# A change to a kernel

A Trainium2 kernel in Tile. Each change is traced through the code before it is run; then its result is given, and at the end why.

## The inputs

From the reference program:

~~~python
D_MODEL = 1024
BATCH = 1
SEQ = 1024
DEPTH = 1
DEC_BATCH = 1
DEC_SEQ = 32
PAST_LEN = 1024
CHUNK = 64
N_HEADS = 8
HEAD_DIM = 64
D_ATTN = N_HEADS * HEAD_DIM
D_CONV = D_MODEL // 2
CONV_WIDTH = 31
D_FF = ((8 * D_MODEL // 3 + 255) // 256) * 256
Q_BLOCK = 128
RMS_EPS = 1e-6
LN_EPS = 1e-5
NEG = -1e30
D_IN = 2 * D_CONV + 3 * D_ATTN + N_HEADS + 2 * D_MODEL
kernel_name = "hybrid_conformer_fox_stream_step"
_drawn_inputs = setup_inputs
def setup_inputs(seed: int = 0) -> dict:
    key = jax.random.key(seed)
    ks = jax.random.split(key, 24)
    L = DEPTH
    def nrm(k, shape, scale):
        return jax.random.normal(k, shape, jnp.float32) * scale
    return {
        "x_prompt": nrm(ks[0], (BATCH, SEQ, D_MODEL), 1.0),
        "x_sample": nrm(ks[1], (DEC_BATCH, DEC_SEQ, D_MODEL), 1.0),
        "cache_k": nrm(ks[2], (L, DEC_BATCH, PAST_LEN, N_HEADS, HEAD_DIM), 1.0),
        "cache_v": nrm(ks[3], (L, DEC_BATCH, PAST_LEN, N_HEADS, HEAD_DIM), 1.0),
        "cache_logf": jax.nn.log_sigmoid(nrm(ks[4], (L, DEC_BATCH, PAST_LEN, N_HEADS), 1.0) + 3.0),
        "state_conv": nrm(ks[5], (L, DEC_BATCH, CONV_WIDTH - 1, D_CONV), 1.0),
        "norm_mix_g": 1.0 + nrm(ks[6], (L, D_MODEL), 0.02),
        "w_in": nrm(ks[7], (L, D_MODEL, D_IN), D_MODEL ** -0.5),
        "b_f": jax.random.uniform(ks[8], (L, N_HEADS), jnp.float32, 1.0, 5.0),
        "w_dw": nrm(ks[9], (L, CONV_WIDTH, D_CONV), CONV_WIDTH ** -0.5),
        "b_dw": nrm(ks[10], (L, D_CONV), 0.02),
        "ln_g": 1.0 + nrm(ks[11], (L, D_CONV), 0.02),
        "ln_b": nrm(ks[12], (L, D_CONV), 0.02),
        "w_conv_pw": nrm(ks[13], (L, D_CONV, D_MODEL), D_CONV ** -0.5),
        "w_attn_o": nrm(ks[14], (L, D_ATTN, D_MODEL), D_ATTN ** -0.5),
        "w_out": nrm(ks[15], (L, D_MODEL, D_MODEL), D_MODEL ** -0.5),
        "norm_ffn_g": 1.0 + nrm(ks[16], (L, D_MODEL), 0.02),
        "w_gate": nrm(ks[17], (L, D_MODEL, D_FF), D_MODEL ** -0.5),
        "w_up": nrm(ks[18], (L, D_MODEL, D_FF), D_MODEL ** -0.5),
        "w_down": nrm(ks[19], (L, D_FF, D_MODEL), D_FF ** -0.5),
        "final_norm_g": 1.0 + nrm(ks[20], (D_MODEL,), 0.02),
    }
def setup_inputs(seed=0):
    import zlib
    import numpy as np
    out = dict(_drawn_inputs(seed))
    spreads = {}
    factors = {'cache_logf': 3.483,
     'b_dw': 4.112,
     'ln_g': 6.708,
     'ln_b': 8.0,
     'norm_ffn_g': 4.089,
     'final_norm_g': 2.942}
    for name, (base, spread) in spreads.items():
        noise = np.random.default_rng([zlib.crc32(name.encode()), seed]).standard_normal(out[name].shape)
        drawn = base * np.exp(spread * noise) if base else spread * noise
        out[name] = __import__('jax').numpy.asarray(drawn.astype(out[name].dtype))
    for name, factor in factors.items():
        out[name] = (out[name] * factor).astype(out[name].dtype)
    return out
~~~

## The kernel

This version passes the check below. Parts that the changes do not touch are left out, as marked.

~~~python
from collections import deque
from contextlib import ExitStack
import concourse.bass as bass
import concourse.tile as tile
from concourse import mybir
from concourse.masks import make_identity
F32 = mybir.dt.float32
FR = mybir.dt.float32r
AF = mybir.ActivationFunctionType
ALU = mybir.AluOpType
PSUM = bass.MemoryType.PSUM
DRAM = bass.MemoryType.DRAM
P = 128
NP = 1024
NS = 32
T = NP + NS
NCH = 3
CH = T // NCH
TT = (128, 128, 96)
KD = 8
H = 8
DC = 512
NFF = 22
W_Q, W_K, W_V, W_F, W_GC, W_GA = 1024, 1536, 2048, 2560, 2568, 3592
HIST = 30
FF_PARTS = (4, 5, 5, 5, 3)
CW = 264
# ... lines 28 to 39 left out
ROW_RATE, OUT_RATE = 0.45, 0.8
LAG = 4
SIG = 13
WARM = 20
A_SUMS = {1: ((0, 0), (1, 1), ALU.add), 2: ((1, 0), (1, 1), ALU.add), 3: ((0, 0),), 4: ((1, 1),),
          5: ((0, 0), (0, 1), ALU.add), 6: ((1, 0), (0, 0), ALU.subtract), 7: ((0, 1), (1, 1), ALU.subtract)}
B_SUMS = {1: ((0, 0), (1, 1), ALU.add), 2: ((0, 0),), 3: ((0, 1), (1, 1), ALU.subtract),
          4: ((1, 0), (0, 0), ALU.subtract), 5: ((1, 1),), 6: ((0, 0), (0, 1), ALU.add), 7: ((1, 0), (1, 1), ALU.add)}
# ... lines 48 to 54 stand in the diff
def f32(ap):
    return ap.bitcast(F32)
class Plan:
    def __init__(self, slack):
        self.pe = self.act = self.dve = 0.0
        self.s_free, self.t_free = 0.0, [0.0, 0.0]
        self.slack = slack
    def on_pe(self, t):
# ... lines 63 to 76 left out
class Thread:
    def __init__(self, gen):
        self.gen, self.at, self.alive = gen, 0.0, True
    def run(self, now):
        if not self.alive or (self.at is not None and self.at > now):
            return False
        try:
            before = self.at
            self.at = next(self.gen)
            return not (before is None and self.at is None)
# ... lines 87 to 89 left out
class Stream:
# ... lines 91 to 93 left out
    def step(self):
# ... lines 95 to 102 left out
    def tick(self):
        self.credit += self.rate
        while self.alive and self.credit >= 1.0:
            self.credit -= 1.0
            self.step()
class Builder:
    def __init__(self, ctx, tc, I, O):
        self.tc, self.nc, self.I, self.O = tc, tc.nc, I, O
        pool = lambda **kw: ctx.enter_context(tc.tile_pool(**kw))
        self.const = pool(name="const", bufs=1)
        self.sp = pool(name="small", bufs=4)
        self.dram = pool(name="scratch", bufs=1, space=DRAM)
        self.rawp = pool(name="raws", bufs=2, side="right")
# ... lines 116 to 124 stand in the diff
        self.po = pool(name="pso", bufs=1, space=PSUM)
        self.n = 0
        self.streams = []
        self.tasks = deque()
        self.clock = 0
        self.plan = Plan(SLACK)
        self.threads = []
    def name(self, s):
        self.n += 1
        return f"{s}{self.n}"
    def U(self, shape, dt=F32, s="u"):
        return self.up.tile([P] + list(shape), dt, tag="u", name=self.name(s))
    def C(self, dt=F32, s="c"):
        return self.cp.tile([P, CH], dt, tag="c", name=self.name(s))
    def raw_tile(self, k):
        return self.rawp.tile([P, KD, P], F32, tag="raw", name=self.name("raw"))[:, 0:k, :]
    def w_tile(self, s, k):
        return self.wtp.tile([P, KD, P], FR, tag="w", name=self.name(s))[:, 0:k, :]
# ... lines 143 to 146 left out
    def K1(self, shape, s):
        return self.const2.tile([P] + shape[1:], F32, tag=s, name=s)
# ... lines 149 to 156 left out
    def tick(self):
        self.clock += 1
        self.plan.on_pe(0.6)
        if self.tasks and self.tasks[0][0] <= self.clock:
            self.tasks.popleft()[1]()
# ... lines 162 to 168 left out
    def drain_threads(self):
        while self.threads:
            self.run_threads()
            known = [t.at for t in self.threads if t.at is not None]
            if self.threads:
                self.plan.pe = max(self.plan.pe + 0.1, min(known, default=0.0))
    def task(self, fn, delay=2):
        self.tasks.append((self.clock + delay, fn))
    def drain_tasks(self):
        while self.tasks:
            self.tasks.popleft()[1]()
    def drain_one(self, s):
        while s.alive:
            s.step()
# ... lines 183 to 185 left out
    def split(self, src, hi, lo, lo_engine=None, hi_engine=None):
        nc = self.nc
        if hi_engine is None:
            nc.scalar.copy(hi, src)
        else:
            hi_engine.tensor_copy(hi, src)
        (lo_engine or nc.gpsimd).tensor_tensor(lo, src, f32(hi), ALU.subtract)
# ... lines 193 to 218 left out
    def constant_loads(self):
        self.col, at = {}, 0
        for nm, n in (("norm_mix_g", 8), ("norm_ffn_g", 8), ("ln_g", 4), ("ln_b", 4), ("b_dw", 4)):
            self.col[nm] = at, n
            at += n
        self.nrows = at
        self.rows = {}
        self.row_load("norm_mix_g", self.nc.scalar)
    def row_load(self, nm, engine):
        n = self.col[nm][1]
        self.rows[nm] = self.C(s="row")[:, 0:P]
        engine.dma_start(self.rows[nm][0:n], self.I[nm].rearrange("o (k p) -> (o k) p", p=P))
    def late_loads(self):
        nc, I = self.nc, self.I
        for nm in list(self.col)[1:]:
            self.row_load(nm, nc.sync)
        self.dwr = self.U([DC], s="dwr")
        nc.sync.dma_start(self.dwr[0:31], I["w_dw"][0])
        self.st = self.U([DC], s="st")
        nc.sync.dma_start(self.st[0:HIST], I["state_conv"][0, 0])
        self.bf = self.S([P, H])
        nc.sync.dma_start(self.bf, I["b_f"].to_broadcast([P, H]))
        self.wfr = self.U([KD, H], s="wfr")
        nc.sync.dma_start(self.wfr, I["w_in"][0].rearrange("(k p) n -> p k n", p=P)[:, :, W_F:W_F + H])
        self.lf = self.U([17, H], s="lf")
        nc.sync.dma_start(self.lf[:, 8:16, :], I["cache_logf"][0, 0].rearrange("(t p) h -> p t h", p=P))
    def constants(self):
        nc, I = self.nc, self.I
# ... lines 247 to 261 left out
        for _ in range(WARM):
            self.transpose(t[:, 0:P], self.ident, P)
    def vectors(self, names):
        nc = self.nc
        t = self.pst()
        for nm in names:
            o, n = self.col[nm]
            self.transpose(t[:, o:o + n], self.rows.pop(nm)[0:n], n)
        o, e = self.col[names[0]][0], sum(self.col[names[-1]])
        nc.vector.tensor_copy(self.vec[:, o:e], t[:, o:e])
    def late_constants(self):
        nc = self.nc
        self.vectors(list(self.col)[1:])
        self.lnb2 = self.K([P, 4], "lnb2")
        at = self.col["ln_b"][0]
        nc.vector.tensor_scalar(self.lnb2, self.vec[:, at:at + 4], 0.5, None, op0=ALU.mult)
# ... lines 278 to 289 left out
        wf = self.wf = self.U([KD, 2 * H], FR, "wf")
        nc.scalar.copy(wf[:, :, 0:H], self.wfr)
# ... lines 292 to 296 left out
    def jobs(self):
        I = self.I
        w_in = I["w_in"][0].rearrange("(k p) n -> p k n", p=P)
        L = []
        win = lambda o: L.append((w_in[:, :, o:o + P], KD))
# ... lines 302 to 305 left out
        gates = [(s, j) for s in range(2) for j in range(8)]
        self.early, self.late = gates[:16 - LATE], gates[16 - LATE:]
        gate = lambda s, j: win((W_GC, W_GA)[s] + P * j)
        for s, j in self.early:
            gate(s, j)
        for p in range(4):
            win(W_V + P * p)
            win(W_Q + P * p)
# ... lines 314 to 323 stand in the diff
    def w_load(self, i, unit=False):
        if i < len(self.L) and i not in self.raw:
            src, k = self.L[i]
            r = self.U([k, P], s="raw") if unit else self.raw_tile(k)
            self.nc.sync.dma_start(r, src)
            self.raw[i] = r
    def w_split(self, i, unit=False, lo_engine=None, hi_engine=None):
        if i >= len(self.L) or i in self.w:
            return
        self.w_load(i)
        k = self.L[i][1]
        if unit:
            hi, lo = self.U([k, P], FR, "whi"), self.U([k, P], FR, "wlo")
        else:
            hi, lo = self.w_tile("whi", k), self.w_tile("wlo", k)
        with self.tc.high_priority(300):
            self.split(self.raw[i], hi, lo, lo_engine or self.w_engine, hi_engine)
        self.plan.on_act(self.plan.pe, 1.0)
        self.w[i] = (hi, lo)
    def products(self, ps, w, rhs, c, ks, n=CH, cols=None):
        nc = self.nc
        hi, lo = w
        m, total = 0, 3 * len(ks)
        for k in ks:
            xh, xl = rhs(k, c)
            for a, b in ((hi, xh), (hi, xl), (lo, xh)):
                lhs = a[:, k, :] if cols is None else a[:, cols, :]
# ... lines 351 to 354 left out
    def dense(self, rhs, evac, unit_next=False):
        i = self.at
        self.at += 1
# ... lines 358 to 361 left out
        for c in range(NCH):
            ps = self.psd()
            self.products(ps, self.w[i], rhs, c, range(self.L[i][1]))
            evac(c, ps[:, :CH])
        del self.w[i], self.raw[i]
    def dense_group(self, n, rhs, evacs, before=lambda c: None):
        i0 = self.at
        self.at += n
        ks = range(self.L[i0][1])
# ... lines 371 to 380 left out
        for i in range(i0, i0 + n):
            del self.w[i], self.raw[i]
    def load_x(self, c, after=lambda r: None):
        nc, I = self.nc, self.I
        tiles = []
        for r, n in enumerate(TT):
            t0 = CH * c + P * r
            x = self.U([NP], s="x")
            e = min(t0 + n, NP)
            nc.sync.dma_start(x[0:e - t0], I["x_prompt"][0, t0:e])
            if e < t0 + n:
                nc.sync.dma_start(x[e - t0:n], I["x_sample"][0])
            tiles.append(x)
            after(r)
        return tiles
    def x_stats(self, c, xs):
# ... lines 397 to 399 left out
        for r, n in enumerate(TT):
            junk = self.U([NP], s="junk")
# ... lines 402 to 411 left out
        for r, n in enumerate(TT):
# ... lines 413 to 415 left out
        for r, n in enumerate(TT):
# ... lines 417 to 426 left out
    def x_transposed(self, c, k, xs, t=None):
        t = t or self.x_bank(k)
        for r, n in enumerate(TT):
            self.transpose(t[:, P * r:P * r + n], xs[r][:n, P * k:P * k + P], n)
        return t[:, :CH]
    def x_feature(self, c, k, xs):
# ... lines 433 to 435 left out
        raw = self.C(s="xT")
        nc.scalar.copy(raw, t)
        nc.sync.dma_start(self.xT[k, :, CH * c:CH * c + CH], raw)
        yield
        yield from self.normed(c, k, raw, nc.vector if k % 2 == 0 else nc.gpsimd)
    def normed(self, c, k, x, lo_engine):
        xf = self.C(s="xf")
        self.nc.vector.scalar_tensor_tensor(xf, x, self.g("norm_mix_g", k), self.rbc[c], op0=ALU.mult, op1=ALU.mult)
        hi, lo = self.C(FR, "xh"), self.C(FR, "xl")
        self.nc.scalar.copy(hi, xf)
# ... lines 446 to 448 left out
    def x_scaled(self, c, k, xs, t):
        nc = self.nc
        if callable(t):
            t = self.x_transposed(c, k, xs, t())
        yield
        hi, lo = self.C(FR, "xh"), self.C(FR, "xl")
        g = self.g("norm_mix_g", k)
        nc.scalar.activation(hi, t, AF.Copy, scale=g)
        raw = self.C(s="xT")
        nc.scalar.copy(raw, t)
        nc.vector.scalar_tensor_tensor(lo, raw, g, f32(hi), op0=ALU.mult, op1=ALU.subtract)
        self.xn[k, c] = (hi, lo)
        nc.sync.dma_start(self.xT[k, :, CH * c:CH * c + CH], raw)
    def first_products(self, xs):
# ... lines 463 to 466 left out
        def products(i, k):
            hi, lo = self.w[i]
            xh, xl = self.xn[k, 0]
            for m, (a, b) in enumerate(((hi, xh), (lo, xh), (hi, xl))):
                nc.tensor.matmul(ps[i][:, :CH], a[:, k, :], b, start=(k + m == 0), stop=(k == 7 and m == 2))
        def step(c, n=1):
            for _ in range(n):
                next(stats[c], None)
        step(0)
        for i in range(2):
            self.w[i] = self.U([KD, P], FR, "whi"), self.U([KD, P], FR, "wlo")
        def split_half(i, s, *engines):
            self.split(*(x[:, 4 * s:4 * s + 4, :] for x in (self.raw[i],) + self.w[i]), *engines)
        split_half(0, 0, nc.vector)
        self.vectors(["norm_mix_g"])
        ts = [self.x_bank(k) for k in range(4)]
        for r, n in enumerate(TT):
            for k in range(4):
                self.transpose(ts[k][:, P * r:P * r + n], xs[0][r][:n, P * k:P * k + P], n)
            if r == 1:
                step(0)
        for k in range(4):
            features[k] = self.x_scaled(0, k, xs[0], ts[k][:, :CH])
            next(features[k])
        for k in range(4, KD):
            features[k] = self.x_scaled(0, k, xs[0], lambda k=k: self.psd() if k == 4 else self.x_bank(k - 5))
        next(features[4])
        for k in range(KD):
# ... lines 495 to 501 left out
            if k + 5 < KD:
# ... lines 503 to 505 left out
        step(0)
        self.w_split(2, True, nc.gpsimd)
        step(0)
        step(1)
        step(0)
        step(1, 2)
# ... lines 512 to 577 left out
    def prep(self, c, xs):
        for _ in self.stats[c]:
            yield
        todo = [self.x_feature(c, k, xs) for k in range(KD)]
        for k in range(KD + 3):
            for i in (k, k - 1, k - 2, k - 3):
                if 0 <= i < KD:
                    next(todo[i], None)
            if c == 1 and k in (0, 1, 3, 6):
                next(self.stats[2])
            yield
# ... lines 589 to 619 left out
        for src, dst in ((lambda t: self.cut[:, t, :], self.O["conv_prompt"]),
                         (lambda t: self.cus[:, t, NS:], self.O["conv_sample"])):
# ... lines 622 to 628 left out
    def sample_conv(self):
        nc = self.nc
        acc = self.accs = self.C(s="accs")[:, 0:P].rearrange("p (t n) -> p t n", n=NS)
        for t in range(4):
            x = self.U([31, NS], s="taps")
            at = self.cus[:, t, :]
# ... lines 635 to 657 left out
        self.accs = None
        self.cu = None
    def norm_conv(self):
        nc, acc, plan = self.nc, self.acc, self.plan
        self.acc = None
        cs = lambda c: slice(CH * c, CH * c + CH)
# ... lines 664 to 673 left out
        for c in range(NCH):
            yield max(plan.ready(e), plan.t_next())
            ps, at = summed(a, c)
# ... lines 677 to 690 left out
        for c in range(NCH):
            yield max(plan.ready(e), plan.t_next())
            ps, at = summed(a, c)
# ... lines 694 to 730 left out
    def forget_products(self):
        nc, I = self.nc, self.I
# ... lines 733 to 745 left out
    def forget(self):
# ... lines 747 to 753 left out
        ws = self.U([9, 16 + 4 * H], s="ws")
# ... lines 755 to 768 left out
        s2 = a
# ... lines 770 to 779 left out
        for _ in range(3):
# ... lines 781 to 809 left out
    def evac_v(self, p, c, ps):
# ... lines 811 to 819 left out
        def part(s):
# ... lines 821 to 823 left out
            ts = slice(4 * s, 4 * s + 4)
            nc.scalar.copy(vt[:, ts, :], t.rearrange("p (a b) -> p a b", b=P))
            for hh in range(2):
                src = vt[:, ts, 64 * hh:64 * hh + 64]
# ... lines 828 to 838 left out
    def evac_k(self, p, c, ps):
# ... lines 840 to 845 left out
        cs = slice(CH * c, CH * c + n)
# ... lines 847 to 877 left out
        hi, lo = self.C(FR, "qh"), self.C(FR, "ql")
        nc.scalar.activation(hi, ps, AF.Copy, scale=-0.125)
# ... lines 880 to 886 left out
    def q_load(self, p, hh, half):
        q = self.U([2, 512], FR, "q")
        src = self.qd[p, :, 64 * hh:64 * hh + 64, 512 * half:512 * half + 512].rearrange("a p n -> p a n")
# ... lines 890 to 892 left out
    def attention(self):
# ... lines 894 to 897 left out
        def prep(n):
            p, hh, g = items[n]
            h = 2 * p + hh
            if g == 0:
                ckb[p, hh] = self.U([NP], s="ckb")
                nc.sync.dma_start(ckb[p, hh], self.cT[0, h:h + 1, 0:NP].to_broadcast([P, NP]))
            if g % 2 == 0:
                qt[p, hh, g // 2] = self.q_load(p, hh, g // 2)
# ... lines 906 to 965 left out
        def finish(n, o):
# ... lines 967 to 973 left out
            if (hh, g) == (1, 3):
                nc.sync.dma_start(self.od[p, :, 0:NP], osb.pop(p))
                self.k.pop(p)
                self.v.pop(p)
# ... lines 978 to 980 left out
        def score_thread():
            for n in range(N):
# ... lines 983 to 985 left out
                for i in (n, n + 1):
                    if i < N and i not in loaded and self.ready.get(items[i][0]):
                        prep(i)
# ... lines 989 to 1002 left out
        def transpose_thread():
            for n in range(N):
# ... lines 1005 to 1018 left out
                lt.pop((n, 0)), lt.pop((n, 1)), crel.pop(n)
                done["t"] += 1
        def value_thread():
            for n in range(N):
# ... lines 1023 to 1025 left out
                for j in range(g + 1):
# ... lines 1027 to 1029 left out
                    values(n, j, pts.pop((n, j)), o)
# ... lines 1031 to 1040 left out
    def sample_attention(self, u):
        nc, I = self.nc, self.I
        cols = slice(256 * u, 256 * u + 256)
        ck = I["cache_k"][0, 0].rearrange("t h d -> t (h d)").rearrange("(a p) c -> p a c", p=P)[:, :, cols]
        cv = I["cache_v"][0, 0].rearrange("t h d -> t (h d)").rearrange("(a p) c -> p a c", p=P)[:, :, cols]
        kr, vr = [], []
        for i in range(2):
            kr.append(self.U([8, P], s="kr"))
# ... lines 1049 to 1056 left out
        for i in range(4):
            r = slice(32 * i, 32 * i + 32)
            nc.gpsimd.affine_select(l[r, NP:T], l[r, NP:T], pattern=[[-1, NS]], compare_op=ALU.is_ge, fill=BIG, base=0,
# ... lines 1060 to 1064 left out
        for i in range(2):
            kT.append(self.U([NP], s="kT"))
            for s in range(2):
# ... lines 1068 to 1071 left out
                nc.scalar.copy(kT[i][:, 512 * s:512 * s + 512], t)
                plan.t_used(plan.on_act(plan.on_pe(0.44), 0.5))
            vr.append(self.U([8, P], s="vr"))
# ... lines 1075 to 1078 left out
        s2 = self.pst()
        for i in range(2):
            r = slice(64 * i, 64 * i + 64)
# ... lines 1082 to 1085 left out
            nc.tensor.matmul(s2[r, 0:NS], q, self.ksf[:, 2 * u + i, :], start=True, stop=True)
        m1, m2, z = self.S([P, 1]), self.S([P, 1]), self.S([P, 1])
        nc.vector.tensor_tensor_reduce(l[:, 0:NP], s, l[:, 0:NP], 1.0, 3e38, ALU.add, ALU.min, m1)
        nc.vector.tensor_tensor_reduce(l[:, NP:T], s2[:, 0:NS], l[:, NP:T], 1.0, m1, ALU.add, ALU.min, m2)
# ... lines 1090 to 1096 left out
        for a in range(2):
# ... lines 1098 to 1101 left out
            nc.scalar.copy(pT[:, 4 * a:4 * a + 4, :], t.rearrange("p (a b) -> p a b", b=P))
# ... lines 1103 to 1106 left out
        self.transpose(t[0:NS, 0:P], l[:, NP:T], P)
        nc.scalar.copy(pT2[0:NS], t[0:NS, 0:P])
        plan.t_used(plan.on_act(plan.on_pe(0.1), 0.3))
        yield max(plan.ready(max(plan.t_free)), vr_at)
        for i in range(2):
# ... lines 1112 to 1114 left out
            r = slice(64 * i, 64 * i + 64)
# ... lines 1116 to 1118 left out
            for hh in range(2):
                b = slice(64 * hh, 64 * hh + 64)
# ... lines 1121 to 1127 left out
    def gates(self, blocks):
        nc = self.nc
        for s, j in blocks:
            def evac(c, ps):
                x = self.C(s="gate")
                if (s, j) in self.late:
                    nc.scalar.copy(x, ps)
                else:
                    nc.scalar.activation(x, ps, AF.Sigmoid)
                nc.sync.dma_start(self.gd[s, j, :, CH * c:CH * c + CH], x)
                if (s, j) == self.late[-3] and c < 2:
                    g = self.U([T], s="g")
                    nc.sync.dma_start(g, self.gd[0, c])
                    self.loaded[c] = [g[:, CH * i:CH * i + CH] for i in range(NCH)]
                if (s, j) == self.late[-1]:
                    self.conv_operand(c)
            self.dense(self.rx, evac)
    def gate_load(self, s, j, c):
        x = self.C(s="gate")
        self.nc.sync.dma_start(x, self.gd[s, j, :, CH * c:CH * c + CH])
        return x
    def conv_operand(self, c):
        nc = self.nc
        for k in range(KD):
            del self.xn[k, c]
        for t in range(4):
            self.cc[t, c] = self.C(FR, "cch"), self.C(FR, "ccl")
            for i, x in enumerate(self.cc[t, c]):
                nc.sync.dma_start(f32(x), self.ccd[t, i, :, CH * c:CH * c + CH])
    def mixers(self, region):
        nc = self.nc
        rc = lambda k, c: self.cc[k, c]
        loaded = self.loaded
        def gated(j):
            for i in (j, j + 1):
                if i < 8 and i not in loaded:
                    loaded[i] = [self.gate_load(0, i, c) for c in range(NCH)]
# ... lines 1165 to 1171 stand in the diff
            self.dense(rc, gated(j))
        self.cc.clear()
        self.drain_threads()
        region.close()
    def pools(self):
        self.phase.close()
        self.phase = ExitStack()
        return lambda **kw: self.phase.enter_context(self.tc.tile_pool(reuse_waits="tile", **kw))
    def tokens_in_pairs(self):
        pool = self.pools()
        self.pa, self.pb = pool(name="first", bufs=N_A), pool(name="second", bufs=N_B)
        self.tp = pool(name="passing", bufs=N_D)
        self.wx = pool(name="weights2", bufs=N_WX)
        self.rawx = pool(name="raws2", bufs=2)
        self.sums = pool(name="sums", bufs=2)
        self.pd = pool(name="psd2", bufs=7, space=PSUM)
        self.pt = pool(name="pst2", bufs=1, space=PSUM)
        I = self.I
# ... lines 1190 to 1198 stand in the diff
    def Q(self, pool, dt=F32, s="q"):
        return pool.tile([P, 4, CW], dt, tag="q", name=self.name(s))
    def D(self, s="d"):
        return self.tp.tile([P, 2, CW], F32, tag="d", name=self.name(s))
    def start_queue(self, queue, slots):
        self.queue, self.slots, self.raws, self.taken, self.begun = queue, slots, {}, 0, 0
    def fetch(self, ahead):
        while self.begun < min(self.taken + ahead, len(self.queue)):
            i, src = self.begun, self.queue[self.begun]
            k = src.shape[1]
            r = self.raw_in_turn(i % self.slots if i >= 4 else 0, k)
            self.nc.sync.dma_start(r, src)
            self.raws[i] = r
            self.begun += 1
    def raw_in_turn(self, i, k):
        if i < 2:
            return self.raw_tile(k)
        return self.rawx.tile([P, KD, P], F32, tag="raw", name=self.name("rawx"))[:, 0:k, :]
    def take(self):
        self.fetch(1)
        r = self.raws.pop(self.taken)
        self.taken += 1
        return r
    def block(self, later=False):
        r = self.take()
        k = r.shape[1]
        if k <= 4:
            t = self.w_tile("whl", KD)
            hi, lo = t[:, 0:k, :], t[:, 4:4 + k, :]
        else:
            hi, lo = self.w_tile("whi", k), self.w_tile("wlo", k)
        self.nc.scalar.copy(hi, r)
        low = lambda engine: engine.tensor_tensor(lo, r, f32(hi), ALU.subtract)
        if later:
            return (hi, lo), low
        low(self.nc.gpsimd)
        return hi, lo
    def block_products(self, ps, w, rhs, n):
        hi, lo = w
        m, total = 0, 3 * hi.shape[1]
        for k in range(hi.shape[1]):
            xh, xl = rhs(k)
            for a, b in ((hi, xh), (hi, xl), (lo, xh)):
                self.nc.tensor.matmul(ps[:, :n], a[:, k, :], b, start=(m == 0), stop=(m == total - 1))
                m += 1
    def attn_out(self):
# ... lines 1245 to 1258 stand in the diff
            x = o.pop(0)
            if c == 3:
# ... lines 1261 to 1268 stand in the diff
            self.block_products(ps, w, lambda k: (oh[c][0][:, k, :], oh[c][1][:, k, :]), CW)
            nc.vector.tensor_mul(g[:, c, :], ps[:, :CW], g[:, c, :])
        def sums(j, g, m, p):
            if j % 2 == 0:
                mx[p, j // 2] = self.Q(self.pb, FR, "mh"), self.Q(self.pb, FR, "ml")
            cs = slice(2 * p, 2 * p + 2)
            x = g[:, cs, :]
            nc.vector.tensor_add(x, x, m[:, cs, :])
            b = 2 * (j % 2)
            hi, lo = (t[:, b:b + 2, :] for t in mx[p, j // 2])
            nc.scalar.copy(hi, x)
            lows.append(lambda: nc.vector.tensor_tensor(lo, x, f32(hi), ALU.subtract))
        def low():
            while lows:
# ... lines 1283 to 1294 stand in the diff
                products(j, ws[j], gm[j][0], c)
                if c % 2:
                    sums(j, *gm[j], c // 2)
            low()
            if c < 2:
                split_o(c + 2)
            if c == 2:
                nxt = loads(3)
                self.fetch(3)
                w = self.block()
        ws, gm = None, None
        for j in range(3, 8):
            (g, m), wj = nxt, w
# ... lines 1308 to 1316 stand in the diff
                    sums(j, g, m, c // 2)
            g = m = None
        low()
        self.mx = mx
        return w
    def out_proj(self, w):
        nc = self.nc
        xts, accs = [], []
        work = None
        self.z = [{}, {}]
        def xt_load(p, j):
            xts.append(self.D("xt"))
            o = 2 * CW * p
            nc.sync.dma_start(xts[-1].rearrange("p c n -> p (c n)"), self.xT[j, :, o:o + 2 * CW])
        def sum_squares():
            if len(accs) == 2:
                x = accs.pop()
                nc.vector.tensor_add(accs[0], accs[0], x)
# ... lines 1335 to 1345 stand in the diff
            if n + 1 < len(order):
                xt_load(*order[n + 1])
            wj, xt = w, xts.pop(0)
            w, low = self.block(True) if n + 1 < len(order) else (None, None)
            sq = self.D("sq")
            for c in range(2):
                if j % 4 == 0:
                    h[j // 4, c] = self.Q((self.pa, self.pb)[p], s="h")
                ps = self.psd()
                self.block_products(ps, wj, lambda k: (x[:, 2 * (k % 2) + c, :] for x in self.mx[p, k // 2]), CW)
                x = h[j // 4, c][:, j % 4, :]
                nc.vector.tensor_add(x, ps[:, :CW], xt[:, c, :])
                o = CW * (2 * p + c)
                nc.sync.dma_start(self.hd[j, :, o:o + CW], x)
                nc.scalar.activation(sq[:, c, :], x, AF.Square)
                if c == 0:
# ... lines 1362 to 1372 stand in the diff
            if j == 7:
                for k in range(4):
# ... lines 1375 to 1384 stand in the diff
        for c, t in enumerate((self.pst(), self.psd())):
            nc.tensor.matmul(t[:, :CW], self.ones, acc[:, c, :], start=True, stop=True)
            nc.scalar.activation(r[:, c, :], t[:, :CW], AF.Ln, bias=self.eps_rms, scale=1.0 / 1024)
            nc.scalar.activation(a[:, c, :], t[:, :CW], AF.Identity, bias=self.eps_rms, scale=1.0 / 1024)
        acc = None
        nc.scalar.activation(r, r, AF.Exp, scale=-0.5)
        nc.vector.scalar_tensor_tensor(a, a, -0.5, r, op0=ALU.mult, op1=ALU.mult)
# ... lines 1392 to 1395 left out
        left = {q: sum(q in B_SUMS[i] for i in order) for q in h}
        normed = set()
        low = None
        pool = (self.pa, self.pb)[p]
        for i in order:
# ... lines 1401 to 1409 left out
            if len(normed) == 4:
                r = None
            x = h[terms[0]]
            if len(terms) > 1:
                x = self.Q(self.pb, s="sum")
                nc.vector.tensor_tensor(x, h[terms[0]], h[terms[1]], terms[2])
            for q in terms[:2]:
# ... lines 1417 to 1427 stand in the diff
        self.low_part(p, pool, *low)
    def low_part(self, p, pool, i, x, hi):
# ... lines 1430 to 1435 stand in the diff
        def prep(steps):
            for step in steps.split():
                at = int(step[1])
                i = ORDER[at]
                terms = A_SUMS[i]
# ... lines 1441 to 1454 stand in the diff
    def seven_products(self, w, p, between):
        nc = self.nc
        banks = {}
        t, s, y = self.D("t"), self.D("t"), self.D("y")
        t1, t2, t5 = t[:, 0, :], t[:, 1, :], s[:, 0, :]
        y0, y1 = y[:, 0, :], y[:, 1, :]
        copies = {1: t1, 5: t5, 2: t2}
        add = lambda out, a, b, op=ALU.add: nc.vector.tensor_tensor(out, a, b, op)
        for i in ORDER:
            b = BANK[i]
            first = b not in banks
            if first:
                banks[b] = self.psd()[:, :CW]
            hi, lo = w[i]
            zh, zl = self.z[p][i]
            for k in range(4):
                for m, (x, z) in enumerate(((hi, zh), (hi, zl), (lo, zh))):
                    nc.tensor.matmul(banks[b], x[:, k, :], z[:, k, :], start=first and k == m == 0,
                                     stop=i not in copies and k == 3 and m == 2, skip_group_check=True)
            between()
            if i in copies:
                nc.scalar.copy(copies[i], banks[b])
# ... lines 1477 to 1490 left out
                nc.vector.tensor_mul(y0, banks["c"], y0)
        return y
    def unit_load(self, f):
        out = []
        for i, src in enumerate(self.units[f]):
            r = self.raw_in_turn(2 * self.turn + i, KD)
            self.nc.sync.dma_start(r, src)
# ... lines 1498 to 1515 stand in the diff
                    nonlocal w, step
                    if prep and step in steps:
                        w = prep(steps[step])
                    step += 1
                    if n < 2 and p == 0 and n + step > 2:
                        for _ in range(1 + (n + step > 3)):
                            next(work, None)
                if n == p == 1:
                    for _ in work:
                        pass
                y = self.seven_products(cur, p, between)
                o = 2 * CW * p
                queue = nc.scalar if n == NFF else nc.sync
                queue.dma_start(self.hidd[f, :, o:o + 2 * CW], y.rearrange("p c n -> p (c n)"))
                y = None
            if n + 3 < len(order):
                raws.append(self.unit_load(order[n + 3]))
            cur = prep = None
        self.z = w = None
    def ffn_down(self, region):
        nc = self.nc
        pool = self.pools()
        first = pool(name="hidden", bufs=3 * FF_PARTS[0])
        self.up = pool(name="units2", bufs=34 - 3 * FF_PARTS[0])
        self.pd = pool(name="psd3", bufs=4, space=PSUM)
        self.pS = pool(name="pss3", bufs=1, space=PSUM)
        self.pt = pool(name="pst3", bufs=2, space=PSUM)
        wd = self.I["w_down"][0].rearrange("(k p) n -> p k n", p=P)
# ... lines 1544 to 1551 left out
        self.fetch(2)
        w = self.block()
        def hidden(f0, part):
            nf = FF_PARTS[part]
            pool = self.up if part % 2 else first
            new = lambda pool, dt, s: pool.tile([P, T], dt, tag="u", name=self.name(s))
            out = [(new(pool, FR, "hh"), new(pool, FR, "hl")) for _ in range(nf)]
            xs = [new(self.up if part else first, F32, "hid") for _ in range(nf)]
            chunks = [slice(CH * c, CH * c + CH) for c in range(NCH)]
            for cs in chunks if f0 == 1 else (slice(0, T),):
                for f, x in enumerate(xs):
                    nc.sync.dma_start(x[:, cs], self.hidd[(f0 + f) % NFF, :, cs])
            for cs in chunks:
                for x, (hi, lo) in zip(xs, out):
                    self.split(x[:, cs], hi[:, cs], lo[:, cs], nc.vector)
            return out
        hid = hidden(f0, 0)
        for part, nf in enumerate(FF_PARTS):
# ... lines 1570 to 1575 left out
            for j in range(KD):
                if part == 0:
                    h = self.U([T], s="h")
                    nc.sync.dma_start(h, self.hd[j])
                    self.h.append(h)
                h, wj = self.h[j], w
                self.fetch(2)
                if j < KD - 1 or part + 2 < len(FF_PARTS):
                    w = self.block()
# ... lines 1585 to 1592 left out
    def last_part(self, nf, rh):
        nc, I = self.nc, self.I
        ws = []
        for f in range(nf):
            r = self.take()
            hi, lo = self.U([KD, P], FR, "whi"), self.U([KD, P], FR, "wlo")
            self.split(r, hi, lo)
            ws.append((hi, lo))
        self.gf = self.U([NP], s="gf")
        nc.sync.dma_start(self.gf, I["final_norm_g"].rearrange("(o n) -> o n", o=1).to_broadcast([P, NP]))
        self.npair = 0
        ht = []
        for c in range(NCH - 1):
            for j in range(KD):
                ps = self.psd()
                m = 0
                for f in range(nf):
                    xh, xl = rh(f, c)
                    hi, lo = ws[f]
# ... lines 1612 to 1618 left out
            if c == 0:
                self.streams.append(Stream(self.residual_rows(ht), ROW_RATE))
            self.streams.append(Stream(self.output(c), OUT_RATE))
# ... lines 1622 to 1624 left out
        for r, n in enumerate(TT):
# ... lines 1626 to 1629 left out
            for s, (a, e) in enumerate(parts):
                ps = self.psd()
                cols = slice(a, e)
                m = 0
                for f in range(nf):
                    xh, xl = (x[:, P * r:P * r + n] for x in rh(f, c))
                    hi, lo = (x.rearrange("p k n -> p (k n)")[:, cols] for x in ws[f])
# ... lines 1637 to 1641 left out
                nc.vector.tensor_add(h[:n, cols], ps[:n, :e - a], h[:n, cols])
                nc.scalar.activation(y[:n, cols], h[:n, cols], AF.Square, accum_out=ss[:n, s:s + 1])
                nc.gpsimd.tensor_tensor(h[:n, cols], h[:n, cols], self.gf[:n, cols], ALU.mult)
# ... lines 1645 to 1647 left out
    def row_tile(self):
        return self.U([NP], s="y")
    def row_psum(self):
        self.npair += 1
        if self.npair % 2:
            ps = self.pss()
            return ps[:, 0:512], ps[:, 512:NP]
        return self.pst(), self.pst()
    def transpose_rows(self, c, r, n, ps):
        o = CH * c + P * r
        for k in range(KD):
# ... lines 1659 to 1661 left out
    def residual_rows(self, ht):
        for r, n in enumerate(TT):
# ... lines 1664 to 1666 left out
            for s in range(2):
                self.nc.scalar.copy(h[:n, 512 * s:512 * s + 512], ps[s][:n])
            ht.append(h)
            yield
    def output(self, c):
        nc = self.nc
        yield
        for r, n in enumerate(TT):
# ... lines 1675 to 1682 left out
    def write_rows(self, c, r, x, ss, y):
# ... lines 1684 to 1696 left out
        if c < NCH - 1:
            nc.vector.tensor_mul(rstd[:n], rstd[:n], q[:n])
            for s in range(2):
                cols = slice(512 * s, 512 * s + 512)
                nc.vector.scalar_tensor_tensor(y[:n, cols], x[s][:n], rstd[:n], self.gf[:n, cols], op0=ALU.mult,
                                               op1=ALU.mult)
        elif r + 1 < len(TT):
# ... lines 1704 to 1707 left out
        e = min(t0 + n, NP)
# ... lines 1709 to 1711 left out
    def build(self):
# ... lines 1713 to 1718 left out
        self.w_engine = nc.gpsimd
        D = lambda shape, s: self.dram.tile(shape, F32, name=s)
        self.xT = D([KD, P, T], "xT")
        self.qd = D([4, 2, P, NP], "qd")
        self.cT = D([2, H, T], "cT")
        self.od = D([4, P, NP], "od")
        self.ccd = D([4, 2, P, T], "ccd")
# ... lines 1726 to 1731 stand in the diff
        self.ksout = tok("k_sample")
        self.jobs()
        self.constant_loads()
        with self.tc.manual_schedule(engines={mybir.EngineType.SP}):
            r0 = self.raw[0] = self.raw_tile(KD)
            half = lambda s: nc.sync.dma_start(r0[:, 4 * s:4 * s + 4, :], self.L[0][0][:, 4 * s:4 * s + 4, :])
            xs = {0: self.load_x(0, lambda r: r == 0 and half(0))}
# ... lines 1739 to 1753 left out
        for i in range(4):
            del self.w[i], self.raw[i]
        self.at = 4
# ... lines 1757 to 1759 left out
        self.streams.append(cv)
# ... lines 1761 to 1766 left out
        self.gates(self.early)
        self.forget_products()
        self.streams.append(Stream(self.forget(), FORGET_RATE))
# ... lines 1770 to 1783 left out
        self.gates(self.late)
# ... lines 1785 to 1794 left out
_INS = ["x_prompt", "x_sample", "cache_k", "cache_v", "cache_logf", "state_conv", "norm_mix_g", "w_in", "b_f", "w_dw",
        "b_dw", "ln_g", "ln_b", "w_conv_pw", "w_attn_o", "w_out", "norm_ffn_g", "w_gate", "w_up", "w_down",
# ... lines 1797 to 1801 left out
def kernel(**inputs):
# ... lines 1803 to 1806 left out
    arrays, I, O = {}, {}, {}
    for name in _INS:
        a = _np.ascontiguousarray(inputs[name])
        arrays[f"in_{name}"] = a
        I[name] = nc.dram_tensor(f"in_{name}", a.shape, F32, kind="ExternalInput").ap()
    for name, shape in _OUTS:
        O[name] = nc.dram_tensor(f"out_{name}", shape, F32, kind="ExternalOutput").ap()
    with tile.TileContext(nc) as tc, ExitStack() as ctx:
        Builder(ctx, tc, I, O).build()
    r = _run(nc, [arrays], core_ids=[0])
    return tuple(r.results[0][f"out_{name}"] for name, _ in _OUTS)
~~~

## The check

Each version is built for the chip and then run in the instruction-level simulator with its race detector on. The run must end, and the outputs must be finite and agree with the reference within bounds. A version can fail by a data race, a semaphore race, a deadlock, NaN or inf, wrong values, a read of memory that it has not written, or a refusal by the build. The simulator fills memory that was never written with NaN and refuses most reads of bytes that still belong to an earlier tile. Tile gives a tile its slot at its first write; tiles of one tag take their slots in the order in which the code first writes them, while other ready work may be reordered; a deadlock over slots is found when the kernel is built. The race detector takes semaphore waits and drains, with what follows from them, as order. Queue order serves between TensorE's matmuls and transposes, except in the row-tile case below; on another engine it does not order a compute instruction's write after an earlier compute instruction's read, whatever the distance. It also counts as data races, when nothing orders them, two engines on one PSUM bank and 32-partition quadrant, reads included; two matmuls from different row tiles of one tiling mode into one bank and quadrant; and two Pool instructions in which different Q7 cores both read or both write the same 16 partitions, the cores being counted from each operand's start partition. A wait on an engine's compute instruction covers its earlier compute instructions. Most reads of SBUF or PSUM bytes last written under another tensor's name are refused, padding included.

## Change 1, to the kernel above

~~~diff
--- before.py
+++ after.py
@@ -48,7 +48,6 @@
 ORDER = (1, 5, 2, 6, 7, 3, 4)
 EARLY = (1, 5, 7, 4, 3, 2, 6)
 STEPS = {0: "s0", 1: "p0", 2: "s3", 3: "p3", 4: "s4", 5: "p4", 8: "s1", 9: "s2 p1", 10: "p2", 11: "p5", 13: "p6"}
-STEPS_0 = {0: "s0", 1: "s1 p0", 2: "s2 p1", 3: "s3 p2", 4: "s4 p3", 5: "p4 p5", 6: "p6"}
 STEPS_1 = {7: "s0", 8: "s3 p0", 9: "s4 p3", 10: "s1 p4", 11: "s2 p1", 12: "p2 p5", 13: "p6"}
 FIRST = {1: "s0", 2: "s1 p0", 3: "s2 p1", 4: "s3 p2", 5: "s4 p3", 6: "p4", 7: "p5 p6"}
 BANK = {1: "a", 5: "b", 2: "c", 6: "d", 7: "a", 3: "b", 4: "c"}
@@ -116,9 +115,9 @@
         self.wtp = pool(name="weights", bufs=4, side="right")
         self.phase = ExitStack()
         pool = lambda **kw: self.phase.enter_context(tc.tile_pool(**kw))
-        self.const2 = pool(name="const2", bufs=1)
         self.up = pool(name="units", bufs=N_U)
         self.cp = pool(name="chunks", bufs=N_C)
+        self.const2 = pool(name="const2", bufs=1)
         self.pd = pool(name="psd", bufs=3, space=PSUM)
         self.pS = pool(name="pss", bufs=1, space=PSUM)
         self.pt = pool(name="pst", bufs=2, space=PSUM)
@@ -314,10 +313,12 @@
             win(W_K + P * p)
         for s, j in self.late:
             gate(s, j)
-        for w in (I["w_conv_pw"][0], I["w_attn_o"][0]):
-            w = w.rearrange("(k p) n -> p k n", p=P)
-            for j in range(8):
-                L.append((w[:, :, P * j:P * j + P], 4))
+        w = I["w_conv_pw"][0].rearrange("(k p) n -> p k n", p=P)
+        for j in range(8):
+            L.append((w[:, :, P * j:P * j + P], 4))
+        w = self.wo = I["w_attn_o"][0].rearrange("(k p) n -> p k n", p=P)
+        for j in range(2):
+            L.append((w[:, :, P * j:P * j + P], 4))
         self.L = L
         self.raw, self.w = {}, {}
         self.at = 0
@@ -1165,7 +1166,7 @@
             x = loaded.pop(j)
             def evac(c, ps):
                 nc.vector.tensor_mul(x[c], ps, x[c])
-                (nc.sync if j < 7 else nc.gpsimd).dma_start(self.md[j, :, CH * c:CH * c + CH], x[c])
+                (nc.sync if j < 5 else nc.gpsimd).dma_start(self.md[j, :, CH * c:CH * c + CH], x[c])
             return evac
         self.dense_group(2, rc, (gated(0), gated(1)))
         for j in range(2, 8):
@@ -1190,9 +1191,9 @@
         rows = lambda w: w.rearrange("(k p) n -> p k n", p=P)
         cols = lambda w, j: w[:, :, P * j:P * j + P]
         n = len(self.L)
-        self.start_queue([x for x, _ in self.L[-8:]] + [cols(rows(I["w_out"][0]), j) for _ in range(2) for j in range(8)], 4)
+        self.start_queue([cols(self.wo, j) for j in range(8)] + [cols(rows(I["w_out"][0]), j) for _ in range(2) for j in range(8)], 4)
         for i in range(2):
-            self.raws[i] = self.raw.pop(n - 8 + i)
+            self.raws[i] = self.raw.pop(n - 2 + i)
         self.begun = 2
         wg, wu = rows(I["w_gate"][0]), rows(I["w_up"][0])
         self.units = [(cols(wg, f), cols(wu, f)) for f in range(NFF)]
@@ -1245,14 +1246,31 @@
         nc = self.nc
         late = set(self.late)
         o = []
-        for c in range(4):
+        def load_o(c):
             o.append(self.Q(self.pa, s="o"))
             e = min(CW, NP - CW * c)
             nc.sync.dma_start(o[c][:, :, 0:e], self.od[:, :, CW * c:CW * c + e].rearrange("a p n -> p a n"))
+        def gates(j):
+            return [self.Q(self.pb if j < 3 else self.pa, s="gate") for _ in range(2)]
+        def load(x, src, p=None):
+            cs = slice(0, 4) if p is None else slice(2 * p, 2 * p + 2)
+            ts = slice(CW * cs.start, CW * cs.stop)
+            nc.sync.dma_start(x[:, cs, :].rearrange("p c n -> p (c n)"), src[:, ts])
+        gm = [gates(j) for j in range(3)]
+        load_o(0)
+        load_o(1)
+        for p in range(2):
+            for j in range(3):
+                load(gm[j][0], self.gd[1, j], p)
+            if p == 0:
+                load_o(2)
+                load_o(3)
+            for j in range(3):
+                load(gm[j][1], self.md[j], p)
         def loads(j):
-            out = [self.Q(pool, s="gate") for pool in (self.pa, self.pb if j < 3 else self.pa)]
+            out = gates(j)
             for x, src in zip(out, (self.gd[1, j], self.md[j])):
-                nc.sync.dma_start(x.rearrange("p c n -> p (c n)"), src)
+                load(x, src)
             return out
         oh, mx, lows = {}, {}, []
         def split_o(c):
@@ -1261,8 +1279,9 @@
                 nc.vector.tensor_copy(x[:, :, NP - CW * c:CW], self.os)
             oh[c] = self.Q(self.pa, FR, "oh"), self.Q(self.pa, FR, "ol")
             self.split(x, *oh[c], nc.vector)
-        def gate(j, g):
+        def gate(j, g, p=None):
             if (1, j) in late:
+                g = g if p is None else g[:, 2 * p:2 * p + 2, :]
                 nc.scalar.activation(g, g, AF.Sigmoid)
         def products(j, w, g, c):
             ps = self.psd()
@@ -1283,12 +1302,12 @@
                 lows.pop(0)()
         split_o(0)
         ws = [self.block() for _ in range(2)]
-        gm = [loads(j) for j in range(3)]
+        self.fetch(2)
         split_o(1)
-        self.fetch(2)
-        for j in range(3):
-            gate(j, gm[j][0])
         for c in range(4):
+            if c % 2 == 0:
+                for j in range(3):
+                    gate(j, gm[j][0], c // 2)
             for j in range(3):
                 if j == 2 and c == 0:
                     ws.append(self.block())
@@ -1308,9 +1327,11 @@
             gate(j, g)
             self.fetch(3)
             nxt = loads(j + 1) if j < 7 else None
-            w = self.block()
+            w, wlow = self.block(True) if j == 7 else (self.block(), None)
             for c in range(4):
                 products(j, wj, g, c)
+                if c == 0 and wlow:
+                    wlow(nc.vector)
                 if c % 2 == 0:
                     low()
                 else:
@@ -1335,11 +1356,21 @@
         order = [(p, j) for p in range(2) for j in range(8)]
         xt_load(0, 0)
         nc.scalar.preload_act_table_set("natural_log_exp_and_others")
-        first = [self.Q(self.pa, s="raw").rearrange("p c n -> p (c n)")[:, 0:NP].rearrange("p (k n) -> p k n", n=P)
-                 for _ in range(2)]
-        for r, src in zip(first, self.units[0]):
-            nc.sync.dma_start(r, src)
-        prep = self.unit_weights(first, nc.vector, [self.wx] * 7)
+        def tile(dt, s):
+            return self.Q(self.pa, dt, s).rearrange("p c n -> p (c n)")[:, 0:NP].rearrange("p (k n) -> p k n", n=P)
+        preps = []
+        for f in range(2):
+            r = [tile(F32, "raw") for _ in range(2)]
+            for x, src in zip(r, self.units[f]):
+                nc.sync.dma_start(x, src)
+            preps.append(self.unit_weights(r, nc.vector, tile if f else [self.wx] * 7))
+            r = x = None
+        def store(steps):
+            out = preps[1](steps)
+            for i in list(out):
+                hi, lo = out.pop(i)
+                for a, x in enumerate((hi, lo)):
+                    nc.sync.dma_start(self.w1d[ORDER.index(i), :, 4 * a:4 * a + 4, :], f32(x))
         h = {}
         for n, (p, j) in enumerate(order):
             self.fetch(3)
@@ -1362,11 +1393,13 @@
                     if low:
                         low(nc.vector)
                     sum_squares()
+                    if n in FIRST:
+                        preps[0](FIRST[n])
                     if n == 8:
                         work = self.pair_operand(0, h0, accs.pop(), EARLY)
                         h0 = None
                 elif n in FIRST:
-                    prep(FIRST[n])
+                    store(FIRST[n])
                 for _ in range((c if n == 8 else 1 + c) if work else 0):
                     next(work, None)
             accs.append(sq)
@@ -1375,10 +1408,13 @@
                     del self.mx[p, k]
                 if p == 0:
                     h0, h = h, {}
+            if n == 14:
+                self.turn = 0
+                self.third = self.unit_load(2)
         sum_squares()
         for _ in work:
             pass
-        self.unit, self.work = prep(""), self.pair_operand(1, h, accs.pop(), ORDER)
+        self.unit, self.work = preps[0](""), self.pair_operand(1, h, accs.pop(), ORDER)
     def pair_operand(self, p, h, acc, order):
         nc = self.nc
         a, r = self.D("na"), self.D("nr")
@@ -1417,11 +1453,11 @@
                 left[q] -= 1
                 if left[q] == 0:
                     del h[q]
-            hi = self.Q(pool, FR, "zh")
-            nc.scalar.copy(hi, x)
             yield
             if low:
                 self.low_part(p, pool, *low)
+            hi = self.Q(pool, FR, "zh")
+            nc.scalar.copy(hi, x)
             low = i, x, hi
             x = None
             yield
@@ -1430,6 +1466,8 @@
         lo = self.Q(pool, FR, "zl")
         self.nc.vector.tensor_tensor(lo, x, f32(hi), ALU.subtract)
         self.z[p][i] = hi, lo
+    def wx_tile(self, pool):
+        return pool.tile([P, KD, P], FR, tag="w", name=self.name("whl"))
     def unit_weights(self, r, lo_engine, pools):
         nc = self.nc
         out, sums = {}, {}
@@ -1441,14 +1479,14 @@
                 a = [r[b][:, 4 * h:4 * h + 4, :] for b, h in terms[:2]]
                 if step[0] == "s":
                     if len(terms) > 1:
-                        sums[i] = self.sums.tile([P, 4, P], F32, tag="s", name=self.name("ws"))
+                        sums[i] = pools(F32, "ws")[:, 0:4, :] if callable(pools) else self.sums.tile([P, 4, P], F32, tag="s", name=self.name("ws"))
                         nc.vector.tensor_tensor(sums[i], a[0], a[1], terms[2])
                 else:
-                    t = pools[at].tile([P, KD, P], FR, tag="w", name=self.name("whl"))
+                    t = pools(FR, "whl") if callable(pools) else self.wx_tile(pools[at])
                     out[i] = t[:, 0:4, :], t[:, 4:8, :]
                     self.split(sums.pop(i, a[0]), *out[i], lo_engine)
                 a = None
-                if len(out) == 7:
+                if step == "p6":
                     r.clear()
             return out
         return prep
@@ -1498,18 +1536,26 @@
             out.append(r)
         self.turn = 1 - self.turn
         return out
+    def second_unit(self):
+        out = {}
+        for at, i in enumerate(ORDER):
+            t = self.wx_tile(self.wtp if at < 3 else self.wx)
+            self.nc.sync.dma_start(f32(t), self.w1d[at])
+            out[i] = t[:, 0:4, :], t[:, 4:8, :]
+        return out
     def ffn_up(self):
         nc = self.nc
         order = list(range(NFF)) + [0]
-        self.turn = 0
-        raws = deque([self.unit_load(order[1]), self.unit_load(order[2])])
+        raws = deque([self.third])
         w, work = self.unit, self.work
-        self.unit = self.work = None
+        self.third = self.unit = self.work = None
         for n, f in enumerate(order):
             cur, prep = w, None
-            if raws:
-                prep = self.unit_weights(raws.popleft(), nc.gpsimd if n else nc.vector, [self.wtp] * 3 + [self.wx] * 4)
-            steps = (STEPS_0, STEPS_1, STEPS)[min(n, 2)]
+            if n == 0:
+                w = self.second_unit()
+            elif raws:
+                prep = self.unit_weights(raws.popleft(), nc.gpsimd, [self.wtp] * 3 + [self.wx] * 4)
+            steps = STEPS_1 if n == 1 else STEPS
             step = 0
             for p in (0, 1) if 0 < n < NFF else (n > 0,):
                 def between():
@@ -1726,6 +1772,7 @@
         self.gd = D([2, KD, P, T], "gd")
         self.md, self.hd = D([KD, P, T], "md"), D([KD, P, T], "hd")
         self.hidd = D([NFF, P, T], "hidd")
+        self.w1d = D([7, P, KD, P], "w1d")
         tok = lambda nm: self.O[nm][0, 0].rearrange("t h d -> t (h d)")
         self.kout = tok("k_prompt").rearrange("(t p) c -> p t c", p=P)
         self.vout = tok("v_prompt").rearrange("(t p) c -> p t c", p=P)
~~~

### Trace

1. Hunks in order.
   - `STEPS_0` goes.
   - `const2` opens after `units` and `chunks`.
   - `L` ends with two `w_attn_o` blocks instead of eight, and `self.wo` is kept.
   - Mixer stores move to gpsimd from j = 5.
   - The queue is built from `self.wo`, and the raws popped are n-2 and n-1.
   - `attn_out` loads its first gates in halves, all into `pb` (tag "q").
   - `gate` gets a half argument, and the j = 7 block postpones its low part to VectorE.
   - `out_proj` prepares units 0 and 1. Unit 1 goes through `pa` tiles and DRAM `w1d`.
   - Unit 2 is loaded at n = 14.
   - `pair_operand` makes `hi` after a yield.
   - `unit_weights` accepts a callable and clears on "p6".
   - `second_unit` reads `w1d`; `ffn_up` uses it at n = 0.

2. Does anything else still name `STEPS_0`? Its only printed use was the tuple in `ffn_up`, now `STEPS_1 if n == 1 else STEPS`. At n = 0 `prep` is None, and `if prep and step in steps` skips the lookup.

3. `const2` placement. All three pools still enter `self.phase`, sizes are unchanged, and one `self.phase.close()` ends them. Only addresses move, and the next pools use `reuse_waits="tile"`. Which pool holds `self.os` is not printed, but its lifetime rule is unchanged.

4. Are raw[n-2] and raw[n-1] loaded? Before, the entries after the eight conv blocks were attn blocks 0 and 1, at n-8 and n-7. Now they hold the same positions from the front, with n six smaller. `w_load` guards `i < len(self.L)`. The prefetch line inside `dense` is left out, but it reached these two positions before and reaches them still. In the queue, index 2 is `cols(self.wo, 2)` with shape [128, 4, 128], which equals the old item; index 8 is the first `w_out` block.

5. Half loads. `load(x, src, 1)` has cs = 2:4 and ts = 528:1056; x[:, 2:4, :] flattens to 528, so the shapes agree. p = 0 covers 0:528, and together they cover T = 1056. `gate(j, gm[j][0], c // 2)` runs at c = 0 and c = 2, so each half of a gate in `late` gets one Sigmoid before its products at c = 0,1 or 2,3. `sums(j, *gm[j], c // 2)` adds the m half that was loaded. `load_o` fills o in order 0 to 3, all before the first `split_o`; for c = 3, e = 232, and `self.os` fills 232:264.

6. Could six gates starve `pb`? During the first three j, `mx` takes mh and ml for (0,0), (0,1), (1,0), (1,1): 8 tiles, so 14 with the gates. By the end of `attn_out` `mx` holds 2 × 4 pairs, 16 tiles, so the passing code already has N_B of at least 16. Enough.

7. j = 7: `w, wlow = self.block(True) if j == 7 else (self.block(), None)` parses as one conditional. `wlow(nc.vector)` runs at c = 0, before `w` returns, so lo is written before `out_proj` multiplies with it. Its operands are SBUF tensors, legal for VectorE.

8. Unit 1 in `out_proj`. `tile(...)` gives [128, 1056] cut to 1024 and viewed [128, 8, 128]. FIRST by hand:
   - n = 1, "s0": ORDER[0] = 1 has two terms, so a ws tile takes b11 + b00.
   - n = 2, "s1 p0": second ws, then whl 0; `split` writes hi on ScalarE and lo on VectorE. `store` pops entry 1 and writes `w1d[0, :, 0:4, :]` and `w1d[0, :, 4:8, :]`.
   - n = 4, "s3 p2": ORDER[2] = 2 goes to `w1d[2]`.
   - n = 7, "p5 p6": items 3 and 4 have single terms and use `a[0]`; "p6" comes last, then `r.clear()`.

   All seven rows are written whole. Would the old `len(out) == 7` have mattered? The pops keep `out` small, and the new condition avoids that. In STEPS and STEPS_1 "p6" is also the last step, at 13.

9. Unit 0 gets the same FIRST steps at c == 0, on the same loop indices n = 1 to 7, and `preps[0]("")` returns its dict of seven. With `steps.split()` empty, nothing else happens.

10. Could `pa` deadlock? Live at most: 4 raws, 4 h tiles for p = 0, and two ws plus one whl, hence 11. From n = 8 `pair_operand(0, ...)` fills 7 zh and 7 zl from `pa`, kept through the FFN, so N_A is at least 14. The raws' last readers are at n = 7, before those tiles are first written. The locals `r = x = None` and the pops in `store` leave no handle behind. No cycle forms.

11. `pair_operand` reorder: x stays bound across the first yield even if `del h[q]` dropped the dict entry, so `hi` still copies valid data. Tiles were first written sum, zh_i, zl_{i-1}; now sum, zl_{i-1}, zh_i, with no more live than before. The yield count is unchanged, and both drains (`for _ in work`) remain, at the end of `out_proj` and at n = p = 1.

12. Raw rotation. At n = 14 the block taken is index 9 + 14 = 23, the last. Indices 20 and 21 went to `rawp`, 22 and 23 to `rawx`. `unit_load(2)` with turn 0 takes two `rawp` slots, whose earlier tiles have been consumed. Turn becomes 1, so unit 3 (end of n = 0) goes to `rawx`. Unit 4, at the end of n = 1, goes to `rawp` after "p6" cleared unit 2. Consistent.

13. `second_unit` slots: three in `wtp` (4 slots), four in `wx`, the same split as the old unit 1. N_WX is left out; unit 0 alone needs seven. If it is seven, the four `wx` DMAs must await unit 0's releases, while now traced before n = 0's matmuls. Is that a cycle? Those matmuls read unit 0 and z[0] only, neither dependent on the DMAs, and they are on another engine. The order within the tag is fixed, and unit 0 was written first. Steady state already takes six `wtp` tiles over four slots the same way. No cycle is seen.

14. Data path: `f32(t)` of an FR tile takes a same-dtype DMA, allowed on the sync queue; the DMA page limits casting to GpSimd. `w1d[at]` is [128, 8, 128], equal to t. The DMA page of the Trainium skill warns that a shared queue does not order a read after an earlier DMA's write. Here `w1d` is a Tile DRAM tile, so the write-to-read dependency is tracked and waited for. `out[i]` splits 0:4 and 4:8 as `store` laid them.

15. Unit sequence: n = 0 uses unit 0 and sets w to unit 1; n = 1 pops `third` (unit 2) with 14 `between` calls, covering STEPS_1's keys 7 to 13; n = 2 pops unit 3. Each `cur` matches f.

16. Weighing: no fault was found. The riskiest new access is the read of `w1d` into `wx` and `wtp`, closed by `store` writing both halves of all seven rows through tracked DRAM tiles. Residual risk lies in slot counts that are not printed. The forecast is a pass.

Verdict before the run: it passes the check (chance of passing: 82 in 100).

### Result

The version passed the check. It also gave the right result on a Trainium2 chip.

## Why change 1 passed

A near version deadlocked:

~~~text
DeadlockException: Deadlock detected!
Tile ws1426_8302 (needed by I-8303, InstTensorTensor from kernel.py::1483) is waiting for a slot of tag 's' of pool 'sums' (bufs=2); all of that tag's slots are held by ws1417_8232, ws1419_8262.
If the tiles on a line above must be live at the same time, raise bufs= for their tag or give some of them another tag.
  line 1861, in kernel: with tile.TileContext(nc) as tc, ExitStack() as ctx:
~~~

From that version to this one:

~~~diff
--- before.py
+++ after.py
@@ -1480,5 +1480,5 @@
                 if step[0] == "s":
                     if len(terms) > 1:
-                        sums[i] = self.sums.tile([P, 4, P], F32, tag="s", name=self.name("ws"))
+                        sums[i] = pools(F32, "ws")[:, 0:4, :] if callable(pools) else self.sums.tile([P, 4, P], F32, tag="s", name=self.name("ws"))
                         nc.vector.tensor_tensor(sums[i], a[0], a[1], terms[2])
                 else:
~~~

The place that could most easily have broken is the temporary sums of two interleaved preparations. In `out_proj`, at each n in `FIRST`, `preps[0](FIRST[n])` runs when c is 0 and `store(FIRST[n])` when c is 1. "s0" at n = 1 makes one sum for unit 0 and one for unit 1. At n = 2 the string is "s1 p0", so unit 0 asks for its second sum before its own "p0" and before unit 1's.

In the near version all of these came from `self.sums`, tag "s", with `bufs=2`. The third request found both slots taken. The message says this: ws1426_8302 waits, while ws1417_8232 and ws1419_8262 hold all slots. Which preparation owns each tile is likely, not printed: the two "s0" sums, then unit 0's "s1".

The passing line is `pools(F32, "ws")[:, 0:4, :] if callable(pools) else self.sums.tile(...)`. Unit 1 passes the callable `tile`, so its sums are `pa` tiles. In `out_proj` unit 0 alone then uses `sums`, and its worst moment, s before p, holds two. The rule comes from the message: simultaneously live tiles of one tag need that many slots.

The trace in hindsight. Step 16 rested the forecast on steps 8 and 14, the `w1d` path, but the real risk was only half closed. Step 10 counts unit 1's "two ws plus one whl" in `pa`; no step counts the tag "s" slots of `sums` that unit 0 keeps, where two preparations would need three of two. Steps 6, 10 and 13 lean on N_A, N_B and N_WX, whose values are left out; step 4 leans on a left-out prefetch line in `dense`. The pass settles those doubts for this build and simulator run, including the slot order of `second_unit` in step 13, and the chip run gave the right result too.

To carry over. When a second preparation is interleaved with one that already fills a tag's slots, count the tiles of that tag live across both at the point where the next is first written, before either has released one.
